# A change to a kernel

A Trainium2 kernel in Tile. Each change is traced through the code before it is run; then its result is given, and at the end why.

## The inputs

From the reference program:

~~~python
D_MODEL = 1024
BATCH = 1
SEQ = 256
DEPTH = 1
HEAD_DIM = 64
FOX_HEADS = 8
FOX_WIDTH = FOX_HEADS * HEAD_DIM
DIFF_HEADS = 4
DIFF_QK_WIDTH = DIFF_HEADS * 2 * HEAD_DIM
DIFF_V_DIM = 2 * HEAD_DIM
DIFF_V_WIDTH = DIFF_HEADS * DIFF_V_DIM
IN_WIDTH = 3 * FOX_WIDTH + FOX_HEADS + 2 * DIFF_QK_WIDTH + DIFF_V_WIDTH + 2 * D_MODEL
MEM_LEN = 256
CROSS_HEADS = 4
CROSS_WIDTH = CROSS_HEADS * HEAD_DIM
N_GROUPS = 4
EXPERTS_PER_GROUP = 8
N_EXPERTS = N_GROUPS * EXPERTS_PER_GROUP
TOP_K = 2
D_FF_EXPERT = 512
MOE_BLOCK = 256
Q_BLOCK = 128
ROPE_THETA = 10000.0
NORM_EPS = 1e-6
SUBLN_EPS = 1e-5
FGATE_BIAS_INIT = 3.0
DEPTH_2 = 2
CTX_LEN = 256
GRID_W = 64
N_MOD = 9
D_FF = 2816
EPS = 1e-6
A_HEADS = 4
A_HEAD_DIM = 128
A_WIDTH = A_HEADS * A_HEAD_DIM
MLSTM_CHUNK = 128
CONV_W = 3
B_GROUPS = 4
B_GROUP_DIM = 128
B_WIDTH = B_GROUPS * B_GROUP_DIM
SGU_CHUNK = 128
EVEN_IN = 4 * A_WIDTH + 4 * A_HEADS + 2 * B_WIDTH
EVEN_MIX = A_WIDTH + B_WIDTH
C_HEADS = 16
C_KV_HEADS = 4
def setup_inputs(seed=0):
    out = dict(first_inputs(seed))
    for name, value in second_inputs(seed + 1).items():
        if name != "x":
            out[name + "_2"] = value
    return out
def setup_inputs(seed=0):
    import zlib
    import numpy as np
    out = dict(_drawn_inputs(seed))
    spreads = {}
    factors = {'lambda_k1': 8.0,
     'lambda_q2': 8.0,
     'g_diff_sub': 3.488,
     'g_cross': 8.0,
     'g_mem': 8.0,
     'b_group': 32.344,
     'b_expert': 46.104,
     'g_final': 2.71,
     'mlstm_norm_2': 28.962,
     'sgu_norm_2': 23.516,
     'sgu_b_2': 11.827,
     'attn_sink_2': 200.0,
     'g_ffn': 8.0,
     'odd_w_out_2': 2.967}
    for name, (base, spread) in spreads.items():
        noise = np.random.default_rng([zlib.crc32(name.encode()), seed]).standard_normal(out[name].shape)
        drawn = base * np.exp(spread * noise) if base else spread * noise
        out[name] = __import__('jax').numpy.asarray(drawn.astype(out[name].dtype))
    for name, factor in factors.items():
        out[name] = (out[name] * factor).astype(out[name].dtype)
    return out
~~~

## The kernel

This version passes the check below. Parts that the changes do not touch are left out, as marked.

~~~python
import itertools
import math
from contextlib import ExitStack
import numpy as np
import concourse.bass as bass
import concourse.tile as tile
from concourse import mybir
from concourse._compat import with_exitstack
F32 = mybir.dt.float32
F32R = mybir.dt.float32r
BF16 = mybir.dt.bfloat16
I32 = mybir.dt.int32
AF = mybir.ActivationFunctionType
OP = mybir.AluOpType
AX = mybir.AxisListType
PSUM = bass.MemoryType.PSUM
D = 1024
KC = 8
T = 256
NEG = -1.0e30
BIG = 3.0e38
C_IDENT, C_UINC, C_ONES, C_LINC, C_USTR = 0, 128, 256, 384, 512
C_FOLD, C_IOTA, C_DIV4, C_MOD4 = 640, 672, 928, 960
C_PCOL, C_PM32, C_INVF, C_SGN, C_REV, C_SEL, C_N = 992, 993, 994, 995, 996, 1124, 1132
X_LOW, X_UP, X_ROPE, X_AX = 0, 1, 2, 3
ADA_TAGS = ("raw", "k4", "raw", "xh", "k4", "raw", "xl", "k4")
LOW = dict(f=(0, 1), b=(1, 1))
HALVES = (slice(0, 64), slice(64, 128))
ROUNDS = [list(range(4 * r, min(4 * r + 4, 22))) for r in range(6)]
class X2:
    def __init__(self, h, l):
        self.h, self.l = h, l
class Eng:
    def __init__(self, K, real, key):
        self.K, self.real, self.key = K, real, key
    def __getattr__(self, name):
        f = getattr(self.real, name)
        def call(*args, **kw):
            K = self.K
            if K.stream is not None:
                K.tc.cur_priority = K.stream.priority()
            r = f(*args, **kw)
            K.link(self.key, r)
            return r
        return call
class Engines:
    def __init__(self, K, nc):
        for key in ("tensor", "vector", "scalar", "gpsimd", "sync"):
            setattr(self, key, Eng(K, getattr(nc, key), key))
class Stream:
    def __init__(self, K, es, name, bufs, ps_bufs, unit):
        self.K, self.name, self.bufs = K, name, bufs
        self.pool = es.enter_context(K.tc.tile_pool(name=name, bufs=1))
        self.pp = es.enter_context(K.tc.tile_pool(name=name + "p", bufs=ps_bufs, space=PSUM))
        self.n = self.ada = self.lows = 0
        self.sq = None
        self.pool_low = LOW.get(name)
        self.unit = unit
        self.chain, self.side = {}, {}
        self.seg(0, 1)
    def seg(self, start, slope):
        self.start, self.slope, self.done = start, slope, 0.0
    def priority(self):
        return self.K.p0 + 10000000 + int(1000 * (self.start + self.slope * self.done))
    def low(self, nc):
        self.lows += 1
        return nc.gpsimd if self.pool_low and self.lows % self.pool_low[1] < self.pool_low[0] else nc.vector
    def t(self, tag, shape, dt=F32):
        self.n += 1
        return self.pool.tile(shape, dt, tag=tag, bufs=self.bufs[tag], name=f"{self.name}{tag}{self.n}")
    def ps(self, shape, dt=F32):
        self.n += 1
        return self.pp.tile(shape, dt, tag="ps", name=f"{self.name}ps{self.n}")
class Kern:
    def __init__(self, tc, I, dbg=None):
        self.tc, self.real, self.I, self.dbg = tc, tc.nc, I, dbg
        self.nc = Engines(self, tc.nc)
        self.cur = self.stream = None
        self.p0 = tc.cur_priority
        self.after = {}
    def link(self, key, r):
        if self.cur is None:
            return
        for prev in (self.cur.get(key), self.after.pop(key, None)):
            if prev is None:
                continue
            self.tc.add_manual_dep(
                r.ins, prev, mybir.DependencyInfo(mybir.DependencyClass.NoSync, mybir.DependencyReason.DATA),
                reason="stream order")
        self.cur[key] = r.ins.name
    def mm(self, out, lhsT, rhs, start, stop, **kw):
        self.nc.tensor.matmul(out, lhsT, rhs, start=start, stop=stop, **kw)
        if self.stream is not None:
            n = 1
            for d in rhs.shape[1:]:
                n *= d
            passes = 4 if rhs.dtype == F32 else 1
            self.stream.done += n * passes / 2400 * (min(out.shape[0], 128) / 128 if out.shape[0] == 32 else 1)
    def mm3(self, out, ah, al, bh, bl, start, stop):
        self.mm(out, ah, bh, start, False)
        self.mm(out, ah, bl, False, False)
        self.mm(out, al, bh, False, stop)
    def load(self, S, src):
        raw = S.t("raw", [128, S.unit])
        self.nc.sync.dma_start(raw, src)
        return raw
    def pair(self, S, src):
        if S.unit == 2048:
            raw = self.load(S, src)
            return raw[:, :1024], raw[:, 1024:]
        return [self.load(S, src[:, i * 1024:(i + 1) * 1024]) for i in range(2)]
    def misc(self, S, tag, shape, src, dt=F32):
        t = S.t(tag, shape, dt)
        self.real.gpsimd.dma_start(t, src)
        return t
    def split(self, S, src, n):
        keep, self.cur = self.cur, (S.side if self.cur is not None else None)
        h = S.t("sph", [128, n], F32R)
        l = S.t("spl", [128, n], F32R)
        self.nc.scalar.activation(h, src, AF.Copy)
        S.low(self.nc).tensor_tensor(l, src, h.bitcast(F32), op=OP.subtract)
        self.cur = keep
        return h, l
    def split_to(self, h, l, src, scale=None):
        nc = self.nc
        if scale is None:
            nc.scalar.activation(h, src, AF.Copy)
            nc.vector.tensor_tensor(l, src, h.bitcast(F32), op=OP.subtract)
        else:
            nc.scalar.activation(h, src, AF.Copy, scale=scale)
            nc.vector.scalar_tensor_tensor(l, src, scale, h.bitcast(F32), op0=OP.mult, op1=OP.subtract)
    def proj_f(self, S, raw, nk, X, out, k0=0, start=True, stop=True):
        for a in range(0, nk, 4):
            m = min(4, nk - a)
            h, l = self.split(S, raw[:, a * 128:(a + m) * 128], m * 128)
            for i in range(m):
                k = a + i
                self.mm3(out, h[:, i * 128:(i + 1) * 128], l[:, i * 128:(i + 1) * 128],
                         X.h[k0 + k], X.l[k0 + k], start and k == 0, stop and k == nk - 1)
    def proj_t(self, S, srcs, X, n, out2):
        k = 0
        for raw in (r for src in srcs for r in self.pair(S, src)):
            for a in range(0, 1024, 512):
                h, l = self.split(S, raw[:, a:a + 512], 512)
                for i in range(512 // n):
                    hs, ls = h[:, i * n:(i + 1) * n], l[:, i * n:(i + 1) * n]
                    for b in range(2):
                        s = slice(b * 128, (b + 1) * 128)
                        self.mm3(out2[b], X.h[k][:, s], X.l[k][:, s], hs, ls, k == 0, k == KC - 1)
                    k += 1
    def newton(self, S, src, n, scale, eps):
        nc = self.nc
        v, y, t = S.t("c", [128, n]), S.t("c", [128, n]), S.t("c", [128, n])
        nc.vector.tensor_scalar(v, src, scale, eps, op0=OP.mult, op1=OP.add)
        nc.vector.tensor_scalar(t.bitcast(I32), v.bitcast(I32), 1, None, op0=OP.arith_shift_right)
        nc.vector.tensor_scalar(y.bitcast(I32), t.bitcast(I32), -1.0, float(0x5F3759DF), op0=OP.mult, op1=OP.add)
        u = None
        if n == 2:
            u = S.t("c", [128, n])
            nc.vector.tensor_scalar(u, src, -0.5 * scale, -0.5 * eps, op0=OP.mult, op1=OP.add)
        for _ in range(3):
            if n == 2:
                for i in range(2):
                    nc.vector.scalar_tensor_tensor(t[:, i:i + 1], y[:, i:i + 1], u[:, i:i + 1], y[:, i:i + 1],
                                                   op0=OP.mult, op1=OP.mult)
            else:
                nc.vector.scalar_tensor_tensor(t, y, -0.5, y, op0=OP.mult, op1=OP.mult)
                nc.vector.tensor_tensor(t, t, v, op=OP.mult)
            nc.vector.scalar_tensor_tensor(y, t, 1.5, y, op0=OP.add, op1=OP.mult)
        return y
    def bcast(self, S, cols, n, out):
        d = S.t("k2" if n > 2 else "k1", [128, n, 128])
        self.nc.vector.tensor_tensor(d, self.ident[:, None, :].to_broadcast([128, n, 128]),
                                     cols[:, :, None].to_broadcast([128, n, 128]), op=OP.mult)
        self.mm(out, self.ones, d.rearrange("p a b -> p (a b)"), True, True)
    def sumsq_f(self, S, chunks, out):
        last = len(chunks) - 1
        for c, ap in enumerate(chunks):
            sq = S.t("k1", [128, T])
            self.nc.scalar.activation(sq, ap, AF.Square)
            for b in range(2):
                self.mm(out[:, b:b + 1], sq[:, b * 128:(b + 1) * 128], self.ones[:, 0:1],
                        c == 0 and b == 0, c == last, skip_group_check=True)
    def squares(self, S, res, d):
        nc = self.nc
        for e in [d - 2] * (d > 0) + [d] * (d == 6):
            sq = S.t("k2", [128, 2, T])
            if e == 6:
                for i in range(2):
                    nc.scalar.activation(sq[:, i], res[:, e + i], AF.Square)
                S.sq = [S.sq[:, 0], sq[:, 0], sq[:, 1]]
                continue
            nc.scalar.activation(sq, res[:, e:e + 2], AF.Square)
            if e == 0:
                S.sq = sq
            elif e == 2:
                nc.gpsimd.tensor_tensor(S.sq, S.sq, sq, op=OP.add)
            else:
                nc.vector.tensor_tensor(S.sq, S.sq, sq, op=OP.add)
                nc.vector.tensor_tensor(S.sq[:, 0], S.sq[:, 0], S.sq[:, 1], op=OP.add)
    def rstd_bcast(self, S, chunks, eps):
        st = S.ps([128, 512])
        if S.sq is not None:
            for i, sq in enumerate(S.sq):
                for b in range(2):
                    self.mm(st[:, b:b + 1], sq[:, b * 128:(b + 1) * 128], self.ones[:, 0:1], i == 0 and b == 0, i == 2,
                            skip_group_check=True)
            S.sq = None
        else:
            self.sumsq_f(S, chunks, st)
        r = self.newton(S, st[:, 0:2], 2, 1.0 / (128 * len(chunks)), eps)
        bc = S.ps([128, 512])
        self.bcast(S, r, 2, bc[:, :T])
        return bc[:, :T]
    def head_rstd(self, S, y, eps):
        st = S.ps([128, 512])
        for c in range(4):
            sq = S.t("k1", [128, T])
            self.nc.scalar.activation(sq, y[:, c], AF.Square)
            for b in range(2):
                self.mm(st[:, 2 * c + b:2 * c + b + 1], sq[:, b * 128:(b + 1) * 128], self.ones[:, 0:1], True, True)
        return self.newton(S, st[:, 0:8], 8, 1.0 / 128, eps)
    def head_bcast(self, S, rstd):
        for u in range(2):
            bc = S.ps([128, 512])
            self.bcast(S, rstd[:, 4 * u:4 * u + 4], 4, bc)
            for i in range(2):
                yield bc[:, i * T:(i + 1) * T]
    def split_all(self, S, chunks, scale=None):
        xh = S.t("xh", [128, KC, T], F32R)
        xl = S.t("xl", [128, KC, T], F32R)
        for c in range(KC):
            self.split_to(xh[:, c], xl[:, c], chunks[c], scale)
        return X2([xh[:, c] for c in range(KC)], [xl[:, c] for c in range(KC)])
    def out_proj(self, S, src, X, res, gate):
        nc = self.nc
        for u in range(4):
            raw = self.pair(S, src[u])
            p = S.ps([128, 2, T])
            for i in range(2):
                self.proj_f(S, raw[i], KC, X, p[:, i])
            if gate is None:
                nc.vector.tensor_tensor(res[:, 2 * u:2 * u + 2], res[:, 2 * u:2 * u + 2], p, op=OP.add)
            else:
                self.update(res, p, gate, 2 * u)
            self.squares(S, res, 2 * u)
    def update(self, res, p, gate, d):
        for i in range(2):
            self.nc.vector.scalar_tensor_tensor(res[:, d + i], p[:, i], gate[:, d + i:d + i + 1], res[:, d + i],
                                                op0=OP.mult, op1=OP.add)
    def norm(self, S, res, g, shift=None, eps=1e-6, tag=None):
        nc = self.nc
        bc = self.rstd_bcast(S, res, eps)
        if tag is None:
            xh, xl = S.t("xh", [128, KC, T], F32R), S.t("xl", [128, KC, T], F32R)
            X = X2([xh[:, c] for c in range(KC)], [xl[:, c] for c in range(KC)])
        else:
            hh, ll = ([S.t(tag, [128, 4, T], F32R) for _ in range(2)] for _ in range(2))
            X = X2([hh[c // 4][:, c % 4] for c in range(KC)], [ll[c // 4][:, c % 4] for c in range(KC)])
# ... lines 260 to 273 left out
    def gated(self, S, src, n, out=None):
        nc = self.nc
        tag = "k1" if n <= 256 else "k2"
        t = S.t(tag, [128, n])
        nc.scalar.activation(t, src, AF.Tanh, scale=0.5)
        a = out if out is not None else S.t(tag, [128, n])
        nc.vector.scalar_tensor_tensor(a, t, 1.0, src, op0=OP.add, op1=OP.mult)
        return a
    def ffn(self, S, res, X, l, j, gate, other=()):
        nc = self.nc
        w_in, w_out = self.I["ffn_in"], self.I["ffn_out"]
        hh, hl = {}, {}
        tiles = {}
        def gate_up(f):
            raw = self.pair(S, w_in[l, j, f])
            if f == 0:
                p = [S.ps([128, 512])[:, :T] for _ in range(2)]
                for k0 in range(0, KC, 4):
                    w = [self.split(S, raw[s][:, k0 * 128:(k0 + 4) * 128], 512) for s in range(2)]
                    for k in range(4):
                        for s in range(2):
                            q = slice(k * 128, (k + 1) * 128)
                            self.mm3(p[s], w[s][0][:, q], w[s][1][:, q], X.h[k0 + k], X.l[k0 + k],
                                     k0 + k == 0, k0 + k == KC - 1)
            else:
                p = S.ps([128, 2, T])
                p = [p[:, 0], p[:, 1]]
                for s in range(2):
                    self.proj_f(S, raw[s], KC, X, p[s])
            a = self.gated(S, p[0], T)
            h = S.t("k1", [128, T])
            nc.vector.scalar_tensor_tensor(h, a, 0.5, p[1], op0=OP.mult, op1=OP.mult)
            if f % 2 == 0:
                tiles[f // 2] = S.t("k4", [128, 2, 2, T], F32R)
            th = tiles[f // 2]
            hh[f], hl[f] = th[:, f % 2, 0], th[:, f % 2, 1]
            self.split_to(hh[f], hl[f], h)
        def down(r):
            fs = ROUNDS[r]
            n = len(fs)
            p = None
            for u in range(n // 2):
                raw = self.pair(S, w_out[l, j, 2 * r + u])
                for a in range(4):
                    wh, wl = self.split(S, raw[a // 2][:, (a % 2) * 512:(a % 2) * 512 + 512], 512)
                    for dd in range(4 // n):
                        d = (u * 4 + a) * 4 // n + dd
                        if d % 2 == 0:
                            p = S.ps([128, 2, T])
                        for i, f in enumerate(fs):
                            q = slice((dd * n + i) * 128, (dd * n + i + 1) * 128)
                            self.mm3(p[:, d % 2], wh[:, q], wl[:, q], hh[f], hl[f], i == 0, i == n - 1)
                        if d % 2 == 1:
                            self.update(res, p, gate, d - 1)
                            if r == len(ROUNDS) - 1:
                                self.squares(S, res, d - 1)
        done = 0
        for r, fs in enumerate(ROUNDS):
            ahead = fs[-1] + 2 if r < len(ROUNDS) - 2 else 22
            while done < ahead:
                gate_up(done)
                done += 1
                for _ in itertools.islice(other, 2):
                    pass
            down(r)
    def mods_col(self, l, m, r):
        return self.mods[:, l, m, r, :]
    def ada(self, S, l, ms, tags):
        nc = self.nc
        for m in ms:
            p = S.ps([128, 512])
            for k in range(KC):
                tag = tags[S.ada % len(tags)]
                S.ada += 1
                raw = S.t(tag, [128, 1024])
# ... lines 349 to 359 left out
            if m in (1, 4, 7):
                nc.vector.tensor_scalar(out, out, 1.0, None, op0=OP.add)
            elif m in (2, 8):
                nc.vector.tensor_scalar(out, out, 0.5, None, op0=OP.mult)
            yield
    def logsig(self, S, z, shape):
        nc = self.nc
        def tile():
            t = S.t("c", [128, 16])
            if len(shape) == 2:
                return t.rearrange("p (a b) -> p a b", b=shape[1])
            return t.rearrange("p (a b c) -> p a b c", b=shape[1], c=shape[2])
        e, r, t2, q = (tile() for _ in range(4))
        nc.scalar.activation(e, z, AF.Abs)
        nc.scalar.activation(e, e, AF.Exp, scale=-1.0)
# ... lines 375 to 381 left out
        nc.vector.scalar_tensor_tensor(q, q, 1.0, e, op0=OP.add, op1=OP.mult)
        nc.vector.tensor_scalar(r, z, 0.0, None, op0=OP.min)
        nc.vector.scalar_tensor_tensor(r, q, -2.0, r, op0=OP.mult, op1=OP.add)
        return r
    def gates(self, S, src, n, X, bias, out):
        w = self.misc(S, "wg", [128, KC * n], src)
        h, l = S.t("wg", [128, KC * n], F32R), S.t("wg", [128, KC * n], F32R)
        self.split_to(h, l, w)
        p = S.ps([128, 512])
        for b in range(2):
            t = slice(b * 128, (b + 1) * 128)
            for k in range(KC):
                q = slice(k * n, (k + 1) * n)
                self.mm3(p[:, b * n:(b + 1) * n], X.h[k][:, t], X.l[k][:, t], h[:, q], l[:, q], k == 0, k == KC - 1)
        self.nc.vector.tensor_tensor(out, p[:, 0:2 * n].rearrange("p (b n) -> p b n", b=2),
                                     bias[:, None, :].to_broadcast([128, 2, n]), op=OP.add)
    def doubled(self, S):
        t = S.t("c72", [128, 2, 72])
        self.nc.vector.memset(t, 0.0)
        return t, t[:, :, 0:8], t[:, :, 64:72]
    def rows_hl(self, p, R):
        self.nc.scalar.activation(R, p, AF.Copy)
        self.nc.vector.tensor_tensor(R[64:72], p[64:72], R[64:72].bitcast(F32), op=OP.subtract)
    def softmax(self, S, ps, nks):
        nc = self.nc
        n = len(ps)
        nm, sm = S.t("c", [128, n, 2]), S.t("c", [128, n, 2])
        P = [S.t("k2", [128, 2, T]) for _ in range(n)]
        for i, p in enumerate(ps):
            if nks[0] == nks[1]:
                nc.vector.tensor_reduce(nm[:, i], p, axis=AX.X, op=OP.max, negate=True)
            else:
                for b, nk in enumerate(nks):
                    nc.vector.tensor_reduce(nm[:, i, b:b + 1], p[:, b, :nk], axis=AX.X, op=OP.max, negate=True)
            for b, nk in enumerate(nks):
                nc.scalar.activation(P[i][:, b, :nk], p[:, b, :nk], AF.Exp, bias=nm[:, i, b:b + 1],
# ... lines 418 to 420 left out
    def scaled(self, P, r, nks):
        for b, nk in enumerate(nks):
            self.nc.vector.tensor_scalar(P[:, b, :nk], P[:, b, :nk], r[:, b:b + 1], None, op0=OP.mult)
    def rope_tables(self, S):
# ... lines 425 to 434 left out
        lim = 3.1415925
        nc.vector.tensor_scalar(a, a, lim, -lim, op0=OP.min, op1=OP.max)
        rt = S.t("rope", [128, 2, T])
        h = S.t("k1", [128, T])
        nc.scalar.activation(h, a, AF.Sin, scale=0.5)
# ... lines 440 to 444 left out
    def rope(self, S, p, out, cos, sin, perm, scale):
        nc = self.nc
        q = S.t("k1", [128, T])
        nc.scalar.activation(q, p, AF.Copy, scale=scale)
        p2 = S.ps([128, 512])
        self.mm(p2[:, :T], perm, q, True, True)
        t = S.t("k1", [128, T])
        nc.vector.tensor_tensor(t, p2[:, :T], sin, op=OP.mult)
        nc.vector.tensor_tensor(out, q, cos, op=OP.mult)
        nc.vector.tensor_tensor(out, out, t, op=OP.add)
    def first_block(self, S):
        nc, I = self.nc, self.I
        xres = self.xres
        ident = self.ident
        X = self.norm(S, [xres[:, c] for c in range(KC)], self.gains[:, 0])
        mx = self.norm(S, [self.mem[c // 4][:, c % 4] for c in range(KC)], self.gains[:, 2], tag="k4")
        rt = self.rope_tables(S)
        z = S.t("c", [128, 2, 8])
        self.gates(S, I["w_fl"], 8, X, self.small["b_fgate"], z)
        ls = self.logsig(S, z, (2, 8))
        def values(src):
            p2 = [S.ps([128, 512]) for _ in range(2)]
            self.proj_t(S, [src[u] for u in range(2)], X, 512, p2)
            v = S.t("k4", [128, 2, 512])
            for b in range(2):
                nc.scalar.activation(v[:, b], p2[b], AF.Copy)
            return v
# ... lines 472 to 482 left out
        CK = (128, 256)
        def causal(p, b):
            self.mm(p[:, b, b * 128:(b + 1) * 128], self.ident_b, self.low_b, False, b == 1, skip_group_check=True)
        perm = self.misc(S, "ld", [128, 128], I["mats"][:, X_ROPE])
        def queries(src, c, rope):
            raw = self.pair(S, src[c])
            p = S.ps([128, 2, T])
            out = []
# ... lines 491 to 501 left out
        kc, vc = self.kcx, self.vcx
        raw = self.pair(S, I["w_ck"])
        p = S.ps([128, 2, T])
        for n in range(2):
# ... lines 506 to 509 left out
        for b in range(2):
            nc.vector.tensor_copy(vc[:, b], p2[b][:, :T])
        yah, yal = S.t("k4", [128, 4, T], F32R), S.t("k4", [128, 4, T], F32R)
        for c in range(4):
            q, k = qk
# ... lines 515 to 531 left out
            PT = S.t("k4", [128, 2, 2, T])
# ... lines 533 to 544 left out
        vd = values(I["w_dv"])
        yd = S.t("k4", [128, 4, T])
        for c in range(4):
            q, k = qk
# ... lines 549 to 561 left out
            for b, nk in enumerate(CK):
                A = S.t("k1", [128, T])
# ... lines 564 to 568 left out
            AT = S.t("k2", [128, 2, T])
# ... lines 570 to 583 left out
        def branch_gates(n):
            p = S.ps([128, 2, T])
            ts = []
            raw = self.pair(S, I["w_g"][n])
            for s in range(2):
                self.proj_f(S, raw[s], KC, X, p[:, s])
            for s in range(2):
                t = S.t("k1", [128, T])
                nc.scalar.activation(t, p[:, s], AF.Tanh, scale=0.5)
                ts.append(t)
            return ts
        rstd = self.head_rstd(S, yd, 1e-5)
        ahead = branch_gates(0)
        ybh, ybl = S.t("k4", [128, 4, T], F32R), S.t("k4", [128, 4, T], F32R)
        for c, bc in enumerate(self.head_bcast(S, rstd)):
            nc.vector.scalar_tensor_tensor(yd[:, c], yd[:, c], self.gdiff, bc, op0=OP.mult, op1=OP.mult)
# ... lines 600 to 602 left out
        XA = X2([yah[:, i] for i in range(4)], [yal[:, i] for i in range(4)])
        XB = X2([ybh[:, i] for i in range(4)], [ybl[:, i] for i in range(4)])
        mg = [S.t("k4", [128, 4, T]) for _ in range(2)]
        for n in range(8):
            ts = ahead if n == 0 else branch_gates(n)
            if n % 2 == 0:
                rb = self.load(S, I["w_br"][n // 2])
# ... lines 610 to 616 left out
        M = self.split_all(S, [mg[n // 4][:, n % 4] for n in range(8)], 0.5)
        self.out_proj(S, I["w_out"], M, xres, None)
        if self.dbg:
            self.dbg("x1", xres)
        X = self.norm(S, [xres[:, c] for c in range(KC)], self.gains[:, 1])
        raw = self.pair(S, I["w_cq"])
        q = S.t("k2", [128, 2, T])
        p = S.ps([128, 2, T])
        for n in range(2):
            self.proj_f(S, raw[n], KC, X, p[:, n])
        nc.scalar.activation(q, p, AF.Copy, scale=0.125)
        yy = S.t("k4", [128, 2, 2, T], F32R)
        ps = {}
        def scores(c):
            pp = [S.ps([128, 2, T]) for _ in range(2)]
            for b in range(2):
                for s, rows in enumerate(HALVES):
                    self.mm(pp[s][:, b], q[rows, c, b * 128:(b + 1) * 128], kc[rows, c], True, True)
            return pp
# ... lines 636 to 641 left out
        for c in range(2):
            PT = S.t("k4", [128, 2, 2, T])
# ... lines 644 to 658 left out
        Y = X2([yy[:, 0, 0], yy[:, 1, 0]], [yy[:, 0, 1], yy[:, 1, 1]])
        raw = self.load(S, I["w_co"])
# ... lines 661 to 668 left out
    def moe(self, S):
        nc, I, tc = self.nc, self.I, self.tc
        xres = self.xres
        n32 = [S.t("k4", [128, 4, T]) for _ in range(2)]
        keep = [n32[c // 4][:, c % 4] for c in range(KC)]
        bc = self.rstd_bcast(S, [xres[:, c] for c in range(KC)], 1e-6)
# ... lines 675 to 684 left out
        for b in range(2):
            for a in range(2):
# ... lines 687 to 690 left out
                self.split_to(hm[b][0][:, a * 512:(a + 1) * 512], hm[b][1][:, a * 512:(a + 1) * 512], pt)
        scratch = S.t("k4", [128, 1024])
        used = [0]
        def ct(n):
            used[0] += n
            return scratch[:, used[0] - n:used[0]]
# ... lines 697 to 699 left out
        L = ct(72).rearrange("p (b n) -> p b n", b=2)
        tt(L, p[:, :72].rearrange("p (b n) -> p b n", b=2),
           self.small["b_route"][:, None, :].to_broadcast([128, 2, 36]), op=OP.add)
        def first_max(src, n, fill):
            m, i1 = S.t("c", [128, 2]), S.t("c", [128, 2])
            eq, oh = ct(2 * n).rearrange("p (b n) -> p b n", b=2), ct(2 * n).rearrange("p (b n) -> p b n", b=2)
            io = iota[:, None, :n].to_broadcast([128, 2, n])
            red(m, src, axis=AX.X, op=OP.max)
            tt(eq, src, m[:, :, None].to_broadcast([128, 2, n]), op=OP.is_equal)
            ts(eq, eq, -fill, fill, op0=OP.mult, op1=OP.add)
            tt(eq, eq, io, op=OP.add)
            red(i1, eq, axis=AX.X, op=OP.min)
            tt(oh, io, i1[:, :, None].to_broadcast([128, 2, n]), op=OP.is_equal)
            return m, oh
        G = L[:, :, 0:4]
# ... lines 715 to 740 left out
        A = ct(64).rearrange("p (b n) -> p b n", b=2)
# ... lines 742 to 770 left out
        def onehot(base, n, b, shift=None):
            d = S.t("c", [128, 2])
            if shift is None:
                ts(d, dest[:, :, b], -float(base), None, op0=OP.add)
            else:
                tt(d, dest[:, :, b], shift.to_broadcast([128, 2]), op=OP.subtract)
            o, f = S.t("k1", [128, n], F32R), S.t("k1", [128, n])
            ts(f, iota[:, :n], d[:, 0:1], None, op0=OP.is_equal)
            stt(o, iota[:, :n], d[:, 1:2], f, op0=OP.is_equal, op1=OP.add)
            return o
        def scatter(slot):
            s = S.t("k1", [128, T])
            s2 = S.t("k1", [128, T])
            stt(s, rows[:, 0, 0], slot, rows[:, 1, 0], op0=OP.is_equal, op1=OP.mult)
            stt(s2, rows[:, 0, 1], slot, rows[:, 1, 1], op0=OP.is_equal, op1=OP.mult)
            tt(s, s, s2, op=OP.add)
            return s
        def combine(Y, s):
            for d in range(0, KC, 2):
                p = S.ps([128, 2, T])
                for i in range(2):
                    self.mm(p[:, i], Y[:, (d + i) * 128:(d + i + 1) * 128], s, True, True)
                nc.vector.tensor_tensor(xres[:, d:d + 2], xres[:, d:d + 2], p, op=OP.add)
        wg, wu, wd = I["w_eg"], I["w_eu"], I["w_ed"]
        def gather(pair):
            P = [onehot(256 * pair, 256, b) for b in range(2)]
            xg = [S.t("k4", [128, 4, T]) for _ in range(2)]
            for k in range(0, KC, 2):
                p = S.ps([128, 2, T])
                for i in range(2):
                    q = slice((k + i) * 128, (k + i + 1) * 128)
                    for b in range(2):
                        self.mm(p[:, i], hm[b][0][:, q], P[b], b == 0, False)
                        self.mm(p[:, i], hm[b][1][:, q], P[b], False, b == 1)
                nc.scalar.activation(xg[k // 4][:, k % 4:k % 4 + 2], p, AF.Copy)
            return xg
# ... lines 807 to 819 left out
        def experts_out(grp, a):
# ... lines 821 to 832 left out
            Y = S.t("k4", [128, 1024])
# ... lines 834 to 852 left out
        for a, src in enumerate((dest, w)):
# ... lines 854 to 864 left out
        def spill(e, j):
            def units(wt, u):
                return wt[bass.ds(e, 1), u:u + 4, :, bass.ds(j, 1)].rearrange("a k p b n -> p (a k) (b n)")
            P = [onehot(None, 32, b, base) for b in range(2)]
# ... lines 869 to 908 left out
            Y = S.t("k4", [128, 1024])
# ... lines 910 to 931 left out
    def conv_silu(self, S, p, n, scale, out):
        nc = self.nc
        w = self.conv
        x = S.t("k1", [128, T])
        nc.scalar.activation(x, p, AF.Copy, scale=w[:, 1, n:n + 1])
        nc.vector.scalar_tensor_tensor(x[:, 1:], p[:, :T - 1], w[:, 0, n:n + 1], x[:, 1:], op0=OP.mult, op1=OP.add)
        nc.vector.scalar_tensor_tensor(x[:, :T - 1], p[:, 1:], w[:, 2, n:n + 1], x[:, :T - 1],
                                       op0=OP.mult, op1=OP.add)
        t = S.t("k1", [128, T])
        nc.scalar.activation(t, x, AF.Tanh, scale=0.5)
        nc.vector.tensor_scalar(x, x, 0.5 * scale, None, op0=OP.mult)
        nc.vector.scalar_tensor_tensor(out, t, 1.0, x, op0=OP.add, op1=OP.mult)
    def gelu(self, S, src, n, out):
        nc = self.nc
        tag = "k1" if n <= 256 else "k2"
        s, x = S.t(tag, [128, n]), S.t(tag, [128, n])
        nc.scalar.activation(s, src, AF.Square)
        nc.scalar.activation(x, src, AF.Copy, scale=0.5)
        nc.vector.tensor_scalar(s, s, 0.044715, 1.0, op0=OP.mult, op1=OP.add)
        nc.vector.tensor_tensor(s, s, src, op=OP.mult)
        nc.scalar.activation(s, s, AF.Tanh, scale=math.sqrt(2.0 / math.pi))
        nc.vector.scalar_tensor_tensor(out, s, 1.0, x, op0=OP.add, op1=OP.mult)
    def even(self, S, res, X, gate, r):
        nc, I = self.nc, self.I
# ... lines 956 to 979 left out
        B = S.t("gc", [128, 2, 2, 4])
# ... lines 981 to 992 left out
        R = self.ctx_r if r == 1 else S.t("rope", [128, T], F32R)[:72]
# ... lines 994 to 1005 left out
        M = [mix[i // 4][:, i % 4] for i in range(8)]
        def project(h):
            raw = self.pair(S, I["e_qk"][h])
            p = S.ps([128, 2, T])
            for s in range(2):
                self.proj_f(S, raw[s], KC, X, p[:, s])
            q, k = S.t("q1", [128, T]), S.t("q1", [128, T])
            self.conv_silu(S, p[:, 0], h, 1.0, q)
            self.conv_silu(S, p[:, 1], 4 + h, 128.0 ** -0.5, k)
            if r == 1:
                self.real.gpsimd.dma_start(self.d_k[:, h], k)
                return q, None, k
            return q, self.misc(S, "ld", [128, T], self.d_k[:, h]), k
# ... lines 1019 to 1100 left out
        def attend(h, ws):
            ph = S.ps([128, 512])
            for b in range(2):
# ... lines 1104 to 1106 left out
                AT = S.t("k2", [128, nb * 128])
# ... lines 1108 to 1116 left out
        def out_gates(u):
            raw = self.pair(S, I["e_o"][u])
            p = S.ps([128, 2, T])
            for i in range(2):
                self.proj_f(S, raw[i], KC, X, p[:, i])
            t = S.t("k2", [128, 2, T])
            nc.scalar.activation(t, p, AF.Tanh, scale=0.5)
            return t
# ... lines 1125 to 1137 left out
    def odd_kv(self, S, X, k, v, rope):
        nc, I = self.nc, self.I
        raw = self.pair(S, I["o_k"])
        p = S.ps([128, 2, T])
        for n in range(2):
# ... lines 1143 to 1152 left out
    def odd(self, S, S2, res, X, gate):
        nc, I = self.nc, self.I
# ... lines 1155 to 1163 left out
        def project(u):
            raw = self.pair(S, I["o_q"][u] if u >= 0 else I["o_k"])
            pq[u] = S.ps([128, 2, T])
            for i in range(2):
                self.proj_f(S, raw[i], KC, X, pq[u][:, i])
        def turn(u):
            p = pq.pop(u)
            for i in range(2):
                q = S.t("q1", [128, T]) if u >= 0 else k[:, i]
                self.rope(S, p[:, i], q, *rope, 0.125 if u >= 0 else 1.0)
                qs[2 * u + i] = q
        def values():
            p = [S.ps([128, 512]) for _ in range(2)]
            self.proj_t(S, [I["o_v"]], X, T, [q[:, :T] for q in p])
            for b in range(2):
                nc.scalar.activation(v[:, b], p[b][:, :T], AF.Copy)
        def scores(n):
            j, b = n // 2, n % 2
            c = j // 4
            P = S2.t("k4", [128, 2, 512])
# ... lines 1184 to 1190 left out
            for s, pq in enumerate(pqs):
                self.mm(pq[:, o:o + 128], self.ident_b, self.up_b if b else self.low_b, False, True)
                nc.vector.tensor_reduce(nm[:, s:s + 1], pq, axis=AX.X, op=OP.max, negate=True)
            nc.vector.scalar_tensor_tensor(nm, sink, -1.0, nm, op0=OP.mult, op1=OP.min)
            nc.vector.tensor_tensor(sk, sink, nm, op=OP.add)
            for s in range(2):
# ... lines 1197 to 1199 left out
        def shares(P, sm, sk):
            nc.vector.tensor_tensor(sm, sm, sk, op=OP.add)
            nc.vector.reciprocal(sm, sm)
            nc.scalar.activation(P[:, 0], P[:, 0], AF.Copy, scale=sm[:, 0:1])
            nc.vector.tensor_scalar(P[:, 1], P[:, 1], sm[:, 1:2], None, op0=OP.mult)
        def flip(P, PT, b):
            pts = [S2.ps([128, 4, 128]) for _ in range(2)]
            for s in range(2):
                for i in range(4):
                    nc.tensor.transpose(pts[s][:, i], P[:, s, i * 128:(i + 1) * 128], self.ident)
            nc.vector.tensor_copy(PT[0][:, :, b * 128:(b + 1) * 128], pts[0])
            nc.scalar.activation(PT[1][:, :, b * 128:(b + 1) * 128], pts[1], AF.Copy)
# ... lines 1212 to 1216 left out
        P = {0: scores(0), 1: scores(1)}
# ... lines 1218 to 1220 left out
        for n in range(16):
            j, b = n // 2, n % 2
            if b == 0:
                PT = [S.t("k4", [128, 4, T]) for _ in range(2)]
# ... lines 1225 to 1227 left out
            if n < 14:
                P[n + 2] = scores(n + 2)
            if n % 4 == 2 and n < 10:
                project(n // 4 + 2)
            if n % 4 == 3 and n < 11:
                turn(n // 4 + 2)
            if b == 0:
# ... lines 1235 to 1242 left out
        Y = self.split_all(S, [y[:, j] for j in range(KC)])
        self.out_proj(S, I["o_out"], Y, res, gate)
    def modulated(self, S, res, l, m, r):
        return self.norm(S, [res[:, c] for c in range(KC)], self.mods_col(l, m + 1, r), shift=self.mods_col(l, m, r))
    def setup(self, S, es):
        nc, tc, I = self.nc, self.tc, self.I
        cp = es.enter_context(tc.tile_pool(name="cst", bufs=1))
        sp = self.real.sync
        def const(name, shape, src, dt=F32):
            t = cp.tile(shape, dt, name=name)
            self.real.gpsimd.dma_start(t, src)
            return t
        def first(name, shape, src):
            t = cp.tile(shape, F32, name=name)
            sp.dma_start(t, src)
            return t
# ... lines 1259 to 1263 left out
        self.ones = self.cst[:, C_ONES:C_ONES + 128]
        self.mem = [S.t("k4", [128, 4, T]) for _ in range(2)]
        for i in range(2):
            sp.dma_start(self.mem[i], I["mem"][i])
        mb = cp.tile([128, 3, 128], BF16, name="maskb")
# ... lines 1269 to 1272 left out
        sl = cp.tile([128, 8], F32R, name="sel")
# ... lines 1274 to 1276 left out
        def small(name, n, parts=128):
            t = cp.tile([128, n], F32, name="s_" + name)
            src = I[name]
            self.real.gpsimd.dma_start(t[:parts], src if parts == src.shape[0] else src.to_broadcast([parts, n]))
            self.small[name] = t[:parts]
# ... lines 1282 to 1285 left out
        pr, sm = S.t("q1", [128, 2, 64]), cp.tile([128, 4], F32, name="lams")
# ... lines 1287 to 1296 left out
        self.kcx = cp.tile([128, 2, T], F32, name="kcx")
        self.vcx = cp.tile([128, 2, T], F32, name="vcx")
        self.ctx_lf = cp.tile([128, 2, 2, 4], F32, name="ctxlf")
        self.ctx_r = cp.tile([128, T], F32R, name="ctxr")[:72]
        self.ctx_m = cp.tile([128, 1], F32, name="ctxm")[:64]
        self.mods = cp.tile([128, 2, 9, 2, 8], F32, name="mods")
        ct = cp.tile([128, 8, 2], F32, name="ctan")
        nc.scalar.activation(ct, cc, AF.Tanh, scale=0.5)
        nc.vector.scalar_tensor_tensor(ct, ct, 1.0, cc, op0=OP.add, op1=OP.mult)
        self.sc = cp.tile([128, 8, 32], F32, name="scol")
# ... lines 1307 to 1316 left out
        self.d_k = self.dram.tile([128, 4, T], F32, name="dk")
        self.d_v = self.dram.tile([128, 2, 512], F32, name="dv")
        self.d_kc = self.dram.tile([128, 2, T], F32, name="dkc")
        self.d_vc = self.dram.tile([128, 2, T], F32, name="dvc")
SEG = dict(first=(-5000, 1), ada=(0, 0), c0a=(300, 1.25), c0b=(530, 1.3), c0c=(680, 1.3), ada1=(950, 3), c1a=(1050, 3.4),
           route=(-5000, 1), moe=(375, 2.6), tok=(1050, 1.38))
@with_exitstack
def kernel_body(ctx: ExitStack, tc: tile.TileContext, I, out, dbg=None, stop=None):
    K = Kern(tc, I, dbg)
    nc = K.nc
    fore = Stream(K, ctx, "f", dict(raw=3, sph=3, spl=3, xh=1, xl=1, k1=7, k2=4, k4=6, c=16, q1=4, dg=2,
                                    ld=1, dst=6, wg=3, gc=5, c72=1, rope=1), 5, 2048)
    back = Stream(K, ctx, "b", dict(raw=3, sph=3, spl=3, xh=1, xl=1, k1=5, k2=4, k4=3, c=16, q1=2, wg=3, gc=4, c72=1),
                  3, 1024)
    K.dram = ctx.enter_context(tc.tile_pool(name="dram", bufs=1, space=bass.MemoryType.DRAM))
    K.setup(fore, ctx)
    def context():
# ... lines 1334 to 1339 left out
        X = K.modulated(back, c, 0, 0, 1)
# ... lines 1341 to 1344 left out
        X = K.modulated(back, c, 0, 3, 1)
# ... lines 1346 to 1349 left out
        X = K.modulated(back, c, 0, 6, 1)
# ... lines 1351 to 1353 left out
    def context_last():
# ... lines 1355 to 1357 left out
        X = K.modulated(back, c, 1, 0, 1)
# ... lines 1359 to 1361 left out
        X = K.modulated(back, c, 1, 3, 1)
# ... lines 1363 to 1366 left out
    def tokens(l):
        x = K.xres
        X = K.modulated(fore, x, l, 0, 0)
# ... lines 1370 to 1372 left out
        X = K.modulated(fore, x, l, 3, 0)
# ... lines 1374 to 1379 left out
        X = K.modulated(fore, x, l, 6, 0)
# ... lines 1381 to 1406 left out
def _units(w):
    k, n = w.shape
    return w.reshape(k // 128, 128, n // 128, 128).transpose(2, 1, 0, 3).reshape(n // 128, 128, k)
def _rows(w, n):
    per = 2048 // n
    return w.reshape(-1, per, 128, n).transpose(0, 2, 1, 3).reshape(-1, 128, 2048)
def _pairs(a, b=None):
    if b is None:
        a, b = a[0::2], a[1::2]
    return np.concatenate([a, b], -1)
def _cols(v):
    v = v.reshape(v.shape[:-1] + (-1, 128))
    return np.moveaxis(v, -1, 0)
def _feature(x):
    return x.T.reshape(8, 128, 256).transpose(1, 0, 2)
def _consts():
    c = np.zeros((128, C_N), np.float32)
# ... lines 1424 to 1441 left out
def _mats():
    i, j = np.arange(128)[:, None], np.arange(128)[None, :]
    return np.stack([np.where(j <= i, 0.0, NEG), np.where(j >= i, 0.0, NEG), (i ^ 32) == j, (i ^ 1) == j],
                    1).astype(np.float32)
def _axial():
    inv = np.float32(10000.0) ** (-np.arange(16, dtype=np.float32) / np.float32(16))
    t = np.arange(256)
    ang = np.concatenate([(t // 64).astype(np.float32)[:, None] * inv, (t % 64).astype(np.float32)[:, None] * inv], 1)
    f = (np.arange(128) % 64) // 2
    a = np.zeros((128, 2, 256), np.float32)
    a[:, 0] = np.cos(ang.astype(np.float64))[:, f].T
    a[:, 1] = np.sin(ang.astype(np.float64))[:, f].T * np.where(np.arange(128) % 2 == 0, -1.0, 1.0)[:, None]
    return a
def _arrays(i):
    w_in, L = i["w_in"][0], {}
# ... lines 1457 to 1460 left out
    L["ctx"] = _feature(i["ctx_2"][0])
    L["positions"] = i["positions"].reshape(1, 256)
    L["gains"] = _cols(np.stack([i["g_mix"][0], i["g_cross"][0], i["g_mem"][0], i["g_ffn"][0], i["g_final"],
                                 i["final_norm_2"]]))
    L["b_fgate"] = i["b_fgate"].reshape(1, 8)
    L["b_route"] = np.concatenate([i["b_group"], i["b_expert"]], 1)
    L["lam"] = np.concatenate([i["lambda_q1"], i["lambda_k1"], i["lambda_q2"], i["lambda_k2"]], 1)
    L["g_diff"] = i["g_diff_sub"].reshape(128, 1)
    L["w_f"] = _pairs(_units(w_in[:, 0:512]), _units(w_in[:, 512:1024]))
    L["w_fv"] = _rows(w_in[:, 1024:1536], 512)
    L["w_fl"] = w_in[:, 1536:1544].reshape(8, 128, 8).transpose(1, 0, 2).reshape(128, 64)
    L["w_d"] = _pairs(_units(w_in[:, 1544:2056]), _units(w_in[:, 2056:2568]))
    L["w_dv"] = _rows(w_in[:, 2568:3080], 512)
    L["w_g"] = _pairs(_units(w_in[:, 3080:4104]), _units(w_in[:, 4104:5128]))
    L["w_br"] = _pairs(_pairs(_units(i["w_branch_a"][0]), _units(i["w_branch_b"][0])))
    L["w_out"] = _pairs(_units(i["w_out"][0]))
    L["w_cq"] = _pairs(_units(i["w_cq"][0]))[0]
    L["w_ck"], L["w_cv"] = _pairs(_units(i["w_ckv"][0][:, :256]))[0], _rows(i["w_ckv"][0][:, 256:], 256)[0]
    L["w_co"] = _units(i["w_co"][0]).transpose(1, 0, 2).reshape(128, 2048)
    L["w_route"] = np.concatenate([i["w_group"][0], i["w_expert"][0]], 1).reshape(8, 128, 36).transpose(1, 0, 2)
    for n, k in (("w_eg", "w_exp_gate"), ("w_eu", "w_exp_up")):
        L[n] = i[k][0].reshape(8, 4, 8, 128, 512).transpose(0, 2, 3, 1, 4)
    L["w_ed"] = i["w_exp_down"][0].reshape(8, 4, 4, 128, 2, 512).transpose(0, 2, 4, 3, 1, 5).reshape(8, 8, 128, 4, 512)
    L["c2"] = np.stack([i["c_2"][0], i["c_ctx_2"]], 1).reshape(8, 128, 2).transpose(1, 0, 2)
    L["ada_w"] = i["ada_w_2"].reshape(2, 4, 2, 128, 9, 1024).transpose(0, 4, 1, 3, 2, 5).reshape(2, 9, 4, 128, 2048)
    L["ada_b"] = _cols(i["ada_b_2"].reshape(2, 9, 1024))
    L["ffn_in"] = np.stack([np.stack([_pairs(_units(w[:, :2816]), _units(w[:, 2816:])) for w in a])
                            for a in i["ffn_w_in_2"]])
    fo = i["ffn_w_out_2"].reshape(2, 2, 22, 128, 8, 128)
    a = fo[:, :, :20].reshape(2, 2, 5, 4, 128, 2, 4, 128).transpose(0, 1, 2, 5, 4, 6, 3, 7).reshape(2, 2, 10, 128, 2048)
    b = fo[:, :, 20:].transpose(0, 1, 3, 4, 2, 5).reshape(2, 2, 1, 128, 2048)
    L["ffn_out"] = np.concatenate([a, b], 2)
    ew = i["even_w_in_2"][0]
    L["e_qk"] = _pairs(_units(ew[:, :512]), _units(ew[:, 512:1024]))
    L["e_v"] = _rows(ew[:, 1024:1536], 512)
    L["e_o"] = _pairs(_units(ew[:, 1536:2048]))
    L["e_g"] = ew[:, 2048:2064].reshape(8, 128, 16).transpose(1, 0, 2).reshape(128, 128)
    L["e_u"] = _pairs(_units(ew[:, 2064:2576]))
    L["e_sv"] = _rows(ew[:, 2576:3088], 512)
    eo = i["even_w_out_2"][0]
    L["e_out"] = _pairs(_units(np.concatenate([eo[512:], eo[:512]])))
    L["conv"] = _cols(i["mlstm_conv_2"][0])
    L["gate_b"] = i["mlstm_gate_b_2"][0].reshape(1, 16)
    L["mnorm"] = i["mlstm_norm_2"][0].T
    L["sgu_n"] = i["sgu_norm_2"][0].reshape(4, 128).T
    L["wsT"] = i["sgu_ws_2"][0].transpose(2, 0, 1)
    L["sgu_b"] = i["sgu_b_2"][0].reshape(1, 512)
    ow = i["odd_w_qkv_2"][0]
    order = np.array([4 * (2 * c + s) + k for c in range(2) for k in range(4) for s in range(2)])
    L["o_q"] = _pairs(_units(ow[:, :1024].reshape(1024, 16, 64)[:, order].reshape(1024, 1024)))
    L["o_k"] = _pairs(_units(ow[:, 1024:1280]))[0]
    L["o_v"] = _rows(ow[:, 1280:1536], 256)[0]
    L["o_out"] = _pairs(_units(i["odd_w_out_2"][0].reshape(16, 64, 1024)[order].reshape(1024, 1024)))
    L["sink"] = i["attn_sink_2"][:, order]
    return {k: np.ascontiguousarray(v) for k, v in L.items()}
def kernel(**inputs):
# ... lines 1517 to 1520 left out
    I = {k: nc.dram_tensor(f"in_{k}_dram", a.shape, mybir.dt.from_np(a.dtype), kind="ExternalInput").ap()
         for k, a in arrays.items()}
    out = nc.dram_tensor("out_0_dram", (128, KC, T), F32, kind="ExternalOutput").ap()
# ... lines 1524 to 1526 left out
    y = r.results[0]["out_0_dram"]
    return np.ascontiguousarray(y.transpose(1, 0, 2).reshape(1024, 256).T).reshape(1, 256, 1024)
~~~

## The check

Each version is built for the chip and then run in the instruction-level simulator with its race detector on. The run must end, and the outputs must be finite and agree with the reference within bounds. A version can fail by a data race, a semaphore race, a deadlock, NaN or inf, wrong values, a read of memory that it has not written, or a refusal by the build. The simulator fills memory that was never written with NaN and refuses most reads of bytes that still belong to an earlier tile. Tile gives a tile its slot at its first write; tiles of one tag take their slots in the order in which the code first writes them, while other ready work may be reordered; a deadlock over slots is found when the kernel is built.

## Change 1, to the kernel above

~~~diff
--- before.py
+++ after.py
@@ -26,7 +26,7 @@
 ADA_TAGS = ("raw", "k4", "raw", "xh", "k4", "raw", "xl", "k4")
 LOW = dict(f=(0, 1), b=(1, 1))
 HALVES = (slice(0, 64), slice(64, 128))
-ROUNDS = [list(range(4 * r, min(4 * r + 4, 22))) for r in range(6)]
+ROUNDS = [[0, 1]] + [list(range(f, f + 4)) for f in range(2, 22, 4)]
 class X2:
     def __init__(self, h, l):
         self.h, self.l = h, l
@@ -154,18 +154,9 @@
         nc.vector.tensor_scalar(v, src, scale, eps, op0=OP.mult, op1=OP.add)
         nc.vector.tensor_scalar(t.bitcast(I32), v.bitcast(I32), 1, None, op0=OP.arith_shift_right)
         nc.vector.tensor_scalar(y.bitcast(I32), t.bitcast(I32), -1.0, float(0x5F3759DF), op0=OP.mult, op1=OP.add)
-        u = None
-        if n == 2:
-            u = S.t("c", [128, n])
-            nc.vector.tensor_scalar(u, src, -0.5 * scale, -0.5 * eps, op0=OP.mult, op1=OP.add)
         for _ in range(3):
-            if n == 2:
-                for i in range(2):
-                    nc.vector.scalar_tensor_tensor(t[:, i:i + 1], y[:, i:i + 1], u[:, i:i + 1], y[:, i:i + 1],
-                                                   op0=OP.mult, op1=OP.mult)
-            else:
-                nc.vector.scalar_tensor_tensor(t, y, -0.5, y, op0=OP.mult, op1=OP.mult)
-                nc.vector.tensor_tensor(t, t, v, op=OP.mult)
+            nc.vector.scalar_tensor_tensor(t, y, -0.5, y, op0=OP.mult, op1=OP.mult)
+            nc.vector.tensor_tensor(t, t, v, op=OP.mult)
             nc.vector.scalar_tensor_tensor(y, t, 1.5, y, op0=OP.add, op1=OP.mult)
         return y
     def bcast(self, S, cols, n, out):
@@ -193,11 +184,10 @@
             nc.scalar.activation(sq, res[:, e:e + 2], AF.Square)
             if e == 0:
                 S.sq = sq
-            elif e == 2:
+            else:
                 nc.gpsimd.tensor_tensor(S.sq, S.sq, sq, op=OP.add)
-            else:
-                nc.vector.tensor_tensor(S.sq, S.sq, sq, op=OP.add)
-                nc.vector.tensor_tensor(S.sq[:, 0], S.sq[:, 0], S.sq[:, 1], op=OP.add)
+                if e == 4:
+                    nc.vector.tensor_tensor(S.sq[:, 0], S.sq[:, 0], S.sq[:, 1], op=OP.add)
     def rstd_bcast(self, S, chunks, eps):
         st = S.ps([128, 512])
         if S.sq is not None:
@@ -313,7 +303,7 @@
             n = len(fs)
             p = None
             for u in range(n // 2):
-                raw = self.pair(S, w_out[l, j, 2 * r + u])
+                raw = self.pair(S, w_out[l, j, max(2 * r - 1, 0) + u])
                 for a in range(4):
                     wh, wl = self.split(S, raw[a // 2][:, (a % 2) * 512:(a % 2) * 512 + 512], 512)
                     for dd in range(4 // n):
@@ -329,7 +319,7 @@
                                 self.squares(S, res, d - 1)
         done = 0
         for r, fs in enumerate(ROUNDS):
-            ahead = fs[-1] + 2 if r < len(ROUNDS) - 2 else 22
+            ahead = 22 if fs[-1] > 16 or fs[-1] > 12 and S.bufs["k4"] > 3 else fs[-1] + 2
             while done < ahead:
                 gate_up(done)
                 done += 1
@@ -1487,9 +1477,9 @@
     L["ffn_in"] = np.stack([np.stack([_pairs(_units(w[:, :2816]), _units(w[:, 2816:])) for w in a])
                             for a in i["ffn_w_in_2"]])
     fo = i["ffn_w_out_2"].reshape(2, 2, 22, 128, 8, 128)
-    a = fo[:, :, :20].reshape(2, 2, 5, 4, 128, 2, 4, 128).transpose(0, 1, 2, 5, 4, 6, 3, 7).reshape(2, 2, 10, 128, 2048)
-    b = fo[:, :, 20:].transpose(0, 1, 3, 4, 2, 5).reshape(2, 2, 1, 128, 2048)
-    L["ffn_out"] = np.concatenate([a, b], 2)
+    a = fo[:, :, 2:].reshape(2, 2, 5, 4, 128, 2, 4, 128).transpose(0, 1, 2, 5, 4, 6, 3, 7).reshape(2, 2, 10, 128, 2048)
+    b = fo[:, :, :2].transpose(0, 1, 3, 4, 2, 5).reshape(2, 2, 1, 128, 2048)
+    L["ffn_out"] = np.concatenate([b, a], 2)
     ew = i["even_w_in_2"][0]
     L["e_qk"] = _pairs(_units(ew[:, :512]), _units(ew[:, 512:1024]))
     L["e_v"] = _rows(ew[:, 1024:1536], 512)
~~~

### Trace

1. Hunks in order.
- `ROUNDS` changes from five rounds of four plus `[20, 21]` to `[0, 1], [2..5], [6..9], [10..13], [14..17], [18..21]`.
- `newton` drops tile `u` (tag `c`) and always takes the two-op path.
- `squares` moves the e = 4 add from vector to gpsimd; the half-fold stays on vector.
- `down` indexes `w_out[l, j, max(2 * r - 1, 0) + u]`.
- The `ahead` rule, which sets how many `k4` tiles are live, is rewritten.
- `_arrays` puts the two-chunk `ffn_out` unit first.

2. Weights against indices.
- Round 0: n = 2, one u, index 0. Round 1: indices 1, 2. Round 3: 5, 6. Round 5: 9, 10. All eleven units are read once.
- `b` takes f chunks 0 and 1, shape (2,2,2,128,8,128), transposed to (2,2,128,8,2,128) and reshaped to 2048 columns. Column order is d, then f, which matches `(dd * n + i) * 128` with n = 2, where d = 2a + dd.
- `a` takes chunks 2..21, exactly 20, in five groups of four. Group g starts at f = 2 + 4g, which is round g + 1, and its two units are 1 + 2g and 2 + 2g = 2r - 1 + u. The values agree.

3. Does `down` still feed `squares` properly, now that the last round has n = 4? There d = u * 4 + a, so d runs 0..7 and the odd ones call `squares` with 0, 2, 4, 6. The old last round gave the same four calls. At d = 6 the list is `[4, 6]`, so the fold and then the last pair are done. `r == len(ROUNDS) - 1` is r = 5 as before. Order is sound.

4. `squares` on gpsimd: both operands are `k2` tiles in SBUF, float32, all 128 partitions, so the engine's lack of PSUM access does not matter. The GpSimd add at e = 4 follows the GpSimd add at e = 2 on the same partitions per core. The Trainium skill's warning concerns reading partitions that another core wrote; here each core rereads its own. The vector fold reads `S.sq` after a GpSimd write, a cross-engine dependency that Tile covers with a semaphore.

5. `newton` with n = 2: v = src * scale + eps, t = -0.5·y·y, t *= v, y = (t + 1.5)·y. Previously u = -0.5·v carried the factor, so the algebra is the same up to rounding. `t` and `v` are written before being read, both in SBUF from partition 0. One fewer `c` tile relieves the tag.

6. Now `ahead`. Tiles come from `if f % 2 == 0: tiles[f // 2] = S.t("k4", ...)`, so tile i holds f = 2i and 2i + 1 and stays live until the `down` that multiplies by `hh[f], hl[f]`.
- Old rule, round 3 (12..15): ahead 17, tiles 6, 7, 8. Round 4 (16..19): ahead 22, tiles 8, 9, 10. Never more than three, which equals the back stream's `k4=3`.
- New rule, round 0: fs[-1] = 1, ahead 3, tiles 0, 1. Round 1: ahead 7, tiles 1, 2, 3. Round 2: ahead 11, tiles 3, 4, 5.

7. New rule, round 3, fs = 10..13, fs[-1] = 13. On fore, `k4=6` makes `fs[-1] > 12 and S.bufs["k4"] > 3` true, so ahead = 22. Tiles 5 to 10 are live, six in six slots. That fits if no other `k4` tile is held there; `tokens`, which would show whether an `other` generator draws `k4` there, is left out. On back, 13 > 16 is false and 3 > 3 is false, so ahead = 15: tiles 5, 6, 7, three in three.

8. New rule, round 4, fs = 14..17, fs[-1] = 17. The first clause `fs[-1] > 16` holds on any stream, so back also takes ahead = 22. `gate_up(15)` through `gate_up(21)` are all written before `down(4)`. Tiles 7 (14, 15), 8 (16, 17), 9 (18, 19) and 10 (20, 21) are needed together: four tiles in back's three slots. Tile 7 is not released until `down(4)` has used f = 14 and 15 for every d.

9. Can `down(4)` slip ahead of the stalled write in `gate_up(20)`? Its matmuls need no data from tile 10. But `link` gives each instruction a dependency on the previous one of that engine in the stream, whenever `self.cur` is set; only `split` switches to `S.side`. The assignment of `cur` is in the unprinted part of `tile_two_blocks_kernel`, while `Stream` carries `chain` and `side`, whose only printed use is in this ordering.
- Scalar: `split_to(hh[20], ...)` starts with an activation into tile 10 and waits for a slot. The tanh of `gate_up(21)` is linked behind it.
- Vector: the subtract for `hl[20]` needs that activation. The vector ops of `gate_up(21)` and every `update` of `down(4)` are linked behind the subtract.
- Tensor: `gate_up(21)` matmuls can run and fill a PSUM tile that nobody drains.

10. PSUM on back is `ps_bufs` = 3. One buffer is held by f = 21. `down(4)` wants four PSUM tiles, for d = 0-1, 2-3, 4-5 and 6-7, each drained by `update` on vector. The first two take the remaining buffers; d = 4 then has none, since `update` at d = 0 is behind the stalled subtract. So the matmuls on `hh[14]` for d = 4..7 never issue, tile 7 is never released, tile 10 never gets its slot. The circle is closed: tile 10 → tile 7 → PSUM → vector update → tile 10.

11. Does back really run `ffn`? `context` is partly left out, but it shows `K.modulated(back, c, 0, 0, 1)` and `K.modulated(back, c, 0, 6, 1)`, and `mods` 2 and 8 are scaled by 0.5 like FFN gates. The new test on `S.bufs["k4"] > 3` also only makes sense if a stream with three `k4` slots calls it.

12. Weighing: layout, indices, Newton and squares hold. The fourth live `k4` tile on back in round 4 is the one fault, and under stream order it arises on every schedule. The remaining doubt is the unprinted `cur` assignment: without chaining, `down(4)` could overtake. The forecast is a slot deadlock found while the kernel is built.

Verdict before the run: it deadlocks (chance of passing: 6 in 100).

### Result

The version deadlocked.

~~~text
DeadlockException: Deadlock detected!
Tile bk4596_3320 (needed by I-3321, InstActivation from kernel.py::42) is waiting for a slot of tag 'k4' of pool 'b' (bufs=3); all of that tag's slots are held by bk4485_2707, bk4538_3010, bk4567_3165.
Tile bps627_3482 (needed by I-3483, InstMatmult from kernel.py::42) is waiting for a slot of tag 'ps' of pool 'bp' (bufs=3); all of that tag's slots are held by bps599_3327, bps615_3408, bps620_3443.
Tile braw648_3624 (needed by I-3625, InstDMACopy from kernel.py::42) is waiting for a slot of tag 'raw' of pool 'b' (bufs=3); all of that tag's slots are held by braw624_3476, braw635_3548, braw636_3550.
Tile bsph633_3530 (needed by I-3532, InstActivation from kernel.py::42) is waiting for a slot of tag 'sph' of pool 'b' (bufs=3); all of that tag's slots are held by bsph625_3478, bsph628_3495, bsph630_3513.
Tile fraw1667_19278 (needed by I-19279, InstDMACopy from kernel.py::42) is waiting for a slot of tag 'raw' of pool 'f' (bufs=3); all of that tag's slots are held by fraw1627_19077, fraw1647_19172, fraw1648_19175.
Tile fsph1635_19128 (needed by I-19130, InstActivation from kernel.py::42) is waiting for a slot of tag 'sph' of pool 'f' (bufs=3); all of that tag's slots are held by fsph1629_19080, fsph1631_19096, fsph1633_19112.
If the tiles on a line above must be live at the same time, raise bufs= for their tag or give some of them another tag.
  line 1514, in kernel: with tile.TileContext(nc, schedule_with_timeline_sim=True) as tc:
~~~

## Trying a fix

Steps 8 to 10 found it: bk4596_3320 is the fourth tile, and bk4485_2707, bk4538_3010 and bk4567_3165 fill pool 'b' (bufs=3); bps627_3482 is the PSUM stall. Round 4, whose `fs[-1]` is 17, must fall to `fs[-1] + 2` on back.

~~~diff
--- before.py
+++ after.py
@@ -320,5 +320,5 @@
         done = 0
         for r, fs in enumerate(ROUNDS):
-            ahead = 22 if fs[-1] > 16 or fs[-1] > 12 and S.bufs["k4"] > 3 else fs[-1] + 2
+            ahead = 22 if fs[-1] > 17 or fs[-1] > 12 and S.bufs["k4"] > 3 else fs[-1] + 2
             while done < ahead:
                 gate_up(done)
~~~

Back's round 4 now stops at 19, so tiles 7, 8 and 9 fill its three slots; round 5 goes to 22 after `down(4)` frees 7 and 8. Weights and order stay put. Fore is unchanged: round 3 still holds tiles 5 to 10, all six `k4` slots, so a left-out `other` generator drawing `k4` there could deadlock. No fore `k4` wait is in the message, which is mild evidence only. A pass is likely. Chance of passing: 87 in 100.

The patched version passed the check.

The pass confirms that back's stall is gone with `gate_up(19)` to `gate_up(21)` written after `down(4)`. This cures the fault, and gives up only that run-ahead on back. Fore's rule is untouched, so the six-tile doubt did not materialise, as far as left-out `tokens` calls `ffn` there, which is likely. The Newton and `squares` hunks passed only together with the rest, and the patched version was not run on a chip.

## Why change 1 failed

Each `k4` tile serves two f, so the tiles live in a round run from the pair of the round's first f to the pair of the last f written ahead, and the stream's own `bufs` must cover them. The rule comes from Tile's slots and the stream's order: a tile's first write waits for a released slot, and here the release needs the matmuls of `down(4)`, which run out of PSUM buffers because their `update` calls are held behind that write. Before the change, round 4 began at f = 16, so ahead 22 needed three tiles on back.

On a chip. The build stops while the instructions are being ordered, so no program exists and nothing reaches a chip.

The trace in hindsight. The verdict before the run was right. Steps 8 and 10 decided it and hold: the count of four tiles in three slots, and the PSUM circle.

Step 9 rested on the unprinted assignment of `cur`, step 11 on the partly unprinted `context`. The message and the pass together settle step 11: pool 'b' stalls on `k4`, and the one line that ends the stall is in `ffn` and leaves fore as it was. The message also agrees with the chaining of step 9 without printing that assignment. Step 7's doubt about six tiles on fore is met by the patched version, which still asks for tiles 5 to 10 there and passed; that fore calls `ffn` is likely, but rests on left-out lines.

To carry over. When a change shifts loop groupings and lets a producer run further ahead, count the tiles live at each round for every stream against that stream's own `bufs`, including which element pairs straddle a round boundary.
